# Feed-forward second matmul: weight-block sums moved into DRAM scratch tiles, with a reworked loader for the right-hand operands

A Trainium2 kernel in Tile, reviewed for correctness before it was run.

## The reference

~~~python
import jax, jax.numpy as jnp
from jax import lax
import numpy as np
D_MODEL = 1024
BATCH = 1
SEQ = 512
DEPTH = 1
CHUNK = 64
Q_BLOCK = 128
GDN_HEADS = 4
GDN_HEAD_DIM = 128
GDN_WIDTH = GDN_HEADS * GDN_HEAD_DIM
GDN_CONV = 4
SB_HEADS = 8
SB_HEAD_DIM = 64
SB_WIDTH = SB_HEADS * SB_HEAD_DIM
SC_GROUPS = 8
SC_WIDTH = 512
SC_CONV = 3
N_BRANCH = 3
BRANCH_WIDTH = 512
D_FF = 4 * D_MODEL
EPS = 1e-6
_SIZES = (3 * GDN_WIDTH,
          GDN_WIDTH,
          GDN_HEADS,
          GDN_HEADS,
          3 * SB_WIDTH,
          SC_WIDTH,
          SC_WIDTH,
          SC_WIDTH,
          N_BRANCH * D_MODEL)
IN_PROJ_WIDTH = sum(_SIZES)
SPLIT_POINTS = tuple(int(s) for s in np.cumsum(_SIZES)[:-1])
kernel_name = "hybrid_gdn_stickbreak_shortconv_block"
def rms_norm(x, w):
    x32 = x.astype(jnp.float32)
    y = x32 * lax.rsqrt(jnp.mean(x32 * x32, axis=-1, keepdims=True) + EPS)
    return (y * w.astype(jnp.float32)).astype(x.dtype)
def l2_normalize(x):
    return x * lax.rsqrt(jnp.sum(x * x, axis=-1, keepdims=True) + EPS)
def causal_depthwise_conv(x, w):
    k_len, ch = w.shape
    return lax.conv_general_dilated(
        x, w.astype(x.dtype)[:, None, :], window_strides=(1,), padding=[(k_len - 1, 0)],
        dimension_numbers=("NWC", "WIO", "NWC"), feature_group_count=ch)
def gated_delta_rule(q, k, v, g, beta):
    bsz, seq, heads, dk = q.shape
    dv = v.shape[-1]
    n_chunks = seq // CHUNK
    def chunkify(t):
        return jnp.moveaxis(t.reshape((bsz, n_chunks, CHUNK) + t.shape[2:]), 3, 2)
    q, k, v, g, beta = (chunkify(t) for t in (q, k, v, g, beta))
    g = jnp.cumsum(g, axis=-1)
    tri = jnp.tril(jnp.ones((CHUNK, CHUNK), dtype=bool))
    strict = jnp.tril(jnp.ones((CHUNK, CHUNK), dtype=bool), k=-1)
    decay = jnp.exp(jnp.where(tri, g[..., :, None] - g[..., None, :], -jnp.inf))
    k_beta = k * beta[..., None]
    v_beta = v * beta[..., None]
    a_kk = jnp.where(strict, jnp.einsum("bnhcd,bnhed->bnhce", k_beta, k) * decay, 0.0)
    lhs = a_kk + jnp.eye(CHUNK, dtype=a_kk.dtype)
    rhs = jnp.concatenate([v_beta, k_beta * jnp.exp(g)[..., None]], axis=-1)
    sol = lax.linalg.triangular_solve(lhs, rhs, left_side=True, lower=True, unit_diagonal=True)
    u, w = sol[..., :dv], sol[..., dv:]
    a_qk = jnp.where(tri, jnp.einsum("bnhcd,bnhed->bnhce", q, k) * decay, 0.0)
    q_dec = q * jnp.exp(g)[..., None]
    k_dec = k * jnp.exp(g[..., -1:] - g)[..., None]
    g_last = jnp.exp(g[..., -1])
    def step(state, inp):
        q_c, k_c, u_c, w_c, a_c, gl_c = inp
        v_new = u_c - jnp.einsum("bhcd,bhde->bhce", w_c, state)
        o_c = (jnp.einsum("bhcd,bhde->bhce", q_c, state)
               + jnp.einsum("bhcs,bhse->bhce", a_c, v_new))
        state = state * gl_c[..., None, None] + jnp.einsum("bhcd,bhce->bhde", k_c, v_new)
        return state, o_c
    xs = tuple(jnp.moveaxis(t, 1, 0) for t in (q_dec, k_dec, u, w, a_qk, g_last))
    state0 = jnp.zeros((bsz, heads, dk, dv), jnp.float32)
    _, o = lax.scan(step, state0, xs)
    return o.transpose(1, 0, 3, 2, 4).reshape(bsz, seq, heads, dv)
def gdn_branch(qkv, gate, a, b, conv_w, a_log, dt_bias, norm_w):
    bsz, seq, _ = qkv.shape
    out_dtype = qkv.dtype
    qkv = jax.nn.silu(causal_depthwise_conv(qkv, conv_w)).astype(jnp.float32)
    q, k, v = jnp.split(qkv, 3, axis=-1)
    shp = (bsz, seq, GDN_HEADS, GDN_HEAD_DIM)
    q = l2_normalize(q.reshape(shp)) * (GDN_HEAD_DIM ** -0.5)
    k = l2_normalize(k.reshape(shp))
    v = v.reshape(shp)
    beta = jax.nn.sigmoid(b.astype(jnp.float32))
    g = -jnp.exp(a_log.astype(jnp.float32)) * jax.nn.softplus(a.astype(jnp.float32) + dt_bias.astype(jnp.float32))
    o = gated_delta_rule(q, k, v, g, beta)
    o = o * lax.rsqrt(jnp.mean(o * o, axis=-1, keepdims=True) + EPS) * norm_w.astype(jnp.float32)
    o = o * jax.nn.silu(gate.astype(jnp.float32).reshape(shp))
    return o.reshape(bsz, seq, GDN_WIDTH).astype(out_dtype)
def stick_breaking_branch(qkv):
    bsz, seq, _ = qkv.shape
    q, k, v = jnp.split(qkv, 3, axis=-1)
    shp = (bsz, seq, SB_HEADS, SB_HEAD_DIM)
    q, k, v = q.reshape(shp), k.reshape(shp), v.reshape(shp)
    scale = SB_HEAD_DIM ** -0.5
    outs = []
    for blk in range(seq // Q_BLOCK):
        q0 = blk * Q_BLOCK
        k_len = q0 + Q_BLOCK
        z = jnp.einsum("bqhd,bkhd->bhqk", q[:, q0:k_len], k[:, :k_len]).astype(jnp.float32) * scale
        t_idx = q0 + jnp.arange(Q_BLOCK)
        s_idx = jnp.arange(k_len)
        mask = s_idx[None, :] < t_idx[:, None]
        log_1m = jnp.where(mask, jax.nn.log_sigmoid(-z), 0.0)
        after = lax.cumsum(log_1m, axis=3, reverse=True) - log_1m
        att = jnp.where(mask, jnp.exp(jax.nn.log_sigmoid(z) + after), 0.0)
        outs.append(jnp.einsum("bhqk,bkhd->bqhd", att.astype(v.dtype), v[:, :k_len]))
    return jnp.concatenate(outs, axis=1).reshape(bsz, seq, SB_WIDTH)
def short_conv_branch(xin, gate_b, gate_c, conv_w):
    return gate_b * causal_depthwise_conv(gate_c * xin, conv_w)
def setup_inputs(seed: int = 0) -> dict:
    key = jax.random.key(seed)
    ks = jax.random.split(key, 16)
    f32 = jnp.float32
    def normal(k, shape, scale):
        return jax.random.normal(k, shape, f32) * scale
    def gain(k):
        return 1.0 + 0.02 * jax.random.normal(k, (DEPTH, D_MODEL), f32)
    dt = jnp.exp(jax.random.uniform(ks[5], (DEPTH, GDN_HEADS), f32, np.log(1e-3), np.log(1e-1)))
    return {
        "x": jax.random.normal(ks[0], (BATCH, SEQ, D_MODEL), f32),
        "norm_mix_pre": gain(ks[1]),
        "w_in": normal(ks[2], (DEPTH, D_MODEL, IN_PROJ_WIDTH), D_MODEL ** -0.5),
        "conv_qkv_w": normal(ks[3], (DEPTH, GDN_CONV, 3 * GDN_WIDTH), GDN_CONV ** -0.5),
        "gdn_a_log": jnp.log(jax.random.uniform(ks[4], (DEPTH, GDN_HEADS), f32, 1.0, 16.0)),
        "gdn_dt_bias": dt + jnp.log(-jnp.expm1(-dt)),
        "gdn_norm_w": 1.0 + 0.02 * jax.random.normal(ks[6], (DEPTH, GDN_HEAD_DIM), f32),
        "conv_sc_w": normal(ks[7], (DEPTH, SC_CONV, SC_WIDTH), SC_CONV ** -0.5),
        "w_branch": normal(ks[8], (DEPTH, N_BRANCH, BRANCH_WIDTH, D_MODEL), BRANCH_WIDTH ** -0.5),
        "w_out": normal(ks[9], (DEPTH, D_MODEL, D_MODEL), D_MODEL ** -0.5),
        "norm_mix_post": gain(ks[10]),
        "norm_ffn_pre": gain(ks[11]),
        "w_ff1": normal(ks[12], (DEPTH, D_MODEL, D_FF), D_MODEL ** -0.5),
        "w_ff2": normal(ks[13], (DEPTH, D_FF, D_MODEL), D_FF ** -0.5),
        "norm_ffn_post": gain(ks[14]),
    }
def reference(x, norm_mix_pre, w_in, conv_qkv_w, gdn_a_log, gdn_dt_bias, gdn_norm_w, conv_sc_w,
              w_branch, w_out, norm_mix_post, norm_ffn_pre, w_ff1, w_ff2, norm_ffn_post):
    bsz, seq, _ = x.shape
    for l in range(DEPTH):
        h = rms_norm(x, norm_mix_pre[l])
        proj = h @ w_in[l]
        (gdn_qkv, gdn_gate, gdn_a, gdn_b, sb_qkv, sc_x, sc_b, sc_c, gates) = jnp.split(
            proj, SPLIT_POINTS, axis=-1)
        y_a = gdn_branch(gdn_qkv, gdn_gate, gdn_a, gdn_b, conv_qkv_w[l], gdn_a_log[l],
                         gdn_dt_bias[l], gdn_norm_w[l])
        y_b = stick_breaking_branch(sb_qkv)
        y_c = short_conv_branch(sc_x, sc_b, sc_c, conv_sc_w[l])
        gates = jax.nn.sigmoid(gates.reshape(bsz, seq, N_BRANCH, D_MODEL))
        merged = (gates[:, :, 0] * (y_a @ w_branch[l, 0])
                  + gates[:, :, 1] * (y_b @ w_branch[l, 1])
                  + gates[:, :, 2] * (y_c @ w_branch[l, 2]))
        x = x + rms_norm(merged @ w_out[l], norm_mix_post[l])
        h = rms_norm(x, norm_ffn_pre[l])
        f = jnp.square(jax.nn.relu(h @ w_ff1[l])) @ w_ff2[l]
        x = x + rms_norm(f, norm_ffn_post[l])
    return x
_drawn_inputs = setup_inputs
def setup_inputs(seed=0):
    import zlib
    import numpy as np
    out = dict(_drawn_inputs(seed))
    spreads = {}
    factors = {'gdn_norm_w': 21.737,
     'norm_mix_post': 10.551,
     'norm_ffn_pre': 37.306,
     'norm_ffn_post': 60.357}
    for name, (base, spread) in spreads.items():
        noise = np.random.default_rng([zlib.crc32(name.encode()), seed]).standard_normal(out[name].shape)
        drawn = base * np.exp(spread * noise) if base else spread * noise
        out[name] = __import__('jax').numpy.asarray(drawn.astype(out[name].dtype))
    for name, factor in factors.items():
        out[name] = (out[name] * factor).astype(out[name].dtype)
    return out
~~~

## The kernel before

This version passed the check below.

Parts that the change does not touch are left out, as marked.

~~~python
from contextlib import ExitStack
import numpy as np
import concourse.bass as bass
import concourse.tile as tile
from concourse import mybir
from concourse._compat import with_exitstack
F32 = mybir.dt.float32
F32R = mybir.dt.float32r
AF = mybir.ActivationFunctionType
ALU = mybir.AluOpType
P = 128
D = 1024
KT = D // P
T = 512
NB = T // P
EPS = 1e-6
GH = 4
CI_ID, CI_U, CI_V, CI_ONE, CI_NTRI, CI_I2, CI_X0 = 0, 128, 256, 384, 512, 640, 648
CW = 648 + 256
NU = 164
YD = {
    "av1": {0: 1},
# ... lines 23 to 40 left out
SBY = (7, 10)
NX = 2
PFM = 2
WN = 6
IY = (2, 8, 4)
HY = (3, 3, 1)
CY = (4, 1)
DY = (3, 3)
MY = (1,)
GY = (1, 1, 4, 2, 1, 1, 1)
XT = ((), (), (0,), (1, 2), (3, 4), (5, 6), (7,), ())
VW_NM, VW_CQ, VW_CS, VW_NF, VW_GN = 0, 8, 56, 68, 76
VW = 77
@with_exitstack
def trunk_kernel(ctx, tc, keys, xT, xtok, wst, wab, cst, vec, alog, dtb, wpost, wffn, wfpost, out):
    nc = tc.nc
    rf = lambda ap: ap.bitcast(F32)
    cp = ctx.enter_context(tc.tile_pool(name="cp", bufs=1))
    wp = ctx.enter_context(tc.tile_pool(name="wp", bufs=1))
    hp = ctx.enter_context(tc.tile_pool(name="hp", bufs=2))
    gp = ctx.enter_context(tc.tile_pool(name="gp", bufs=64))
    pp = ctx.enter_context(tc.tile_pool(name="pp", bufs=1, space=bass.MemoryType.PSUM))
    dp = ctx.enter_context(tc.tile_pool(name="dp", bufs=1, space=bass.MemoryType.DRAM))
    cnt = [0]
    def nm(s):
        cnt[0] += 1
        return f"{s}_{cnt[0]}"
    def g2(s, dt=F32, shape=(P, 512)):
        return gp.tile(list(shape), dt, tag="g2", name=nm(s))
    def bank(s="c"):
        return pp.tile([P, 512], F32, tag="c", bufs=5, name=nm(s))
    def mbank():
        return pp.tile([P, 512], F32, tag="mm", bufs=3, name=nm("mm"))
    def dep(later, earlier):
        tc.add_manual_dep(
            later.ins,
            earlier.ins.name,
            mybir.DependencyInfo(mybir.DependencyClass.NoSync, mybir.DependencyReason.DATA),
            reason="order of activation tables",
        )
    phase = [None, []]
    def act_phase(name):
        g = nc.scalar.preload_act_table_set(name)
        for e in phase[1]:
            dep(g, e)
        phase[0], phase[1] = g, []
    def act(*a, **k):
        x = nc.scalar.activation(*a, **k)
        dep(x, phase[0])
        phase[1].append(x)
        return x
    wprio = [100]
    class early:
        def __enter__(self):
            self.keep = tc.cur_priority
            tc.cur_priority = wprio[0]
        def __exit__(self, *a):
            wprio[0] = max(wprio[0] + 8, tc.cur_priority)
            tc.cur_priority = self.keep
    uprio = [50000]
    class urgent:
        def __enter__(self):
            self.keep = tc.cur_priority
            tc.cur_priority = uprio[0]
        def __exit__(self, *a):
            uprio[0] = max(uprio[0] + 8, tc.cur_priority)
            tc.cur_priority = self.keep
    startq = []
    def wload(src, n=1024):
        with early():
            raw = wp.tile([P, n], F32, tag="raw", bufs=2, name=nm("raw"), padded_shape=[P, 1024])
            hl = wp.tile([P, 2, n], F32R, tag="hl", bufs=3, name=nm("hl"), padded_shape=[P, 2, 1024])
            x = nc.sync.dma_start(raw, src)
            if startq:
                dep(x, startq[-1])
            nc.scalar.copy(hl[:, 0, :], raw)
            nc.vector.tensor_tensor(hl[:, 1, :], raw, rf(hl[:, 0, :]), ALU.subtract)
        return hl
    def wsrc(n, *key):
        if key not in keys:
            keys.append(key)
        return wst[keys.index(key)][:, :n]
    def wnext(*key):
        return wload(wsrc(1024, *key))
    def mm(o, l, r, start=True, stop=True, more=False):
        return nc.tensor.matmul(o, l, r, start=start, stop=stop, skip_group_check=more)
    def mm3(o, whi, wlo, xhi, xlo, first, last):
        mm(o, whi, xhi, first, False)
        mm(o, whi, xlo, False, False)
        mm(o, wlo, xhi, False, last)
    def split(hi, lo, src):
        nc.scalar.copy(hi, src)
        nc.vector.tensor_tensor(lo, src, rf(hi), ALU.subtract)
    lanes = []
    class Lane:
        def __init__(self, width):
            self.width = width
            self.todo = []
            self.live = []
            lanes.append(self)
        def add(self, name, gen):
            self.todo.append((name, gen))
        def tick(self):
            while self.todo and len(self.live) < self.width:
                self.live.append([*self.todo.pop(0), 0, 0])
            for t in list(self.live):
                t[2] -= 1
                if t[2] > 0:
                    continue
                try:
                    t[2] = next(t[1]) + YD.get(t[0], {}).get(t[3], 0)
                    t[3] += 1
                except StopIteration:
                    self.live.remove(t)
        def busy(self):
            return bool(self.todo or self.live)
    def tick():
        for l in lanes:
            l.tick()
    def finish():
        while any(l.busy() for l in lanes):
            tick()
    tc.cur_priority = 100000
    act_phase("natural_log_exp_and_others")
    cs = cp.tile([P, 648], F32, name="cs")
    ident = cs[:, CI_ID:CI_ID + 128]
    U = cs[:, CI_U:CI_U + 128]
    ones = cs[:, CI_ONE:CI_ONE + 128]
    cr = cp.tile([P, 128], F32R, name="cr")
    vc = cp.tile([P, VW], F32, name="vc")
    half = cp.tile([P, 2], F32, name="half")
# ... lines 172 to 174 left out
    sm = p1.enter_context(tc.tile_pool(name="sm", bufs=1))
# ... lines 176 to 184 left out
    ss = cp.tile([P, NB, 2], F32, name="ss")
    with early():
        nc.scalar.dma_start(vc, vec)
    for k in range(KT):
        with early():
            nm_ = vc[:, VW_NM + k:VW_NM + k + 1]
            nc.sync.dma_start(xk[k], xT[:, k, :])
            raw = g2("raw")
            startq.append(nc.sync.dma_start(raw, wsrc(512, "v", k, 1)))
            if k % 2 == 0:
                w = wp.tile([P, 2, 1024], F32R, tag="hl", bufs=3, name=nm("hl"))
            wv[k] = w[:, :, k % 2 * 512:k % 2 * 512 + 512]
            nc.scalar.mul(xh[k], xk[k], nm_)
            nc.vector.scalar_tensor_tensor(xl[k], xk[k], nm_, rf(xh[k]), ALU.mult, ALU.subtract)
            split(wv[k][:, 0, :], wv[k][:, 1, :], raw)
            for j in XT[k]:
                b, hf = j // 2, j % 2
                t = g2("xt")
                nc.sync.dma_start(t, xtok[:, b, hf * 512:hf * 512 + 512])
                nc.scalar.activation(t, t, AF.Square, scale=1.0 / 32.0, accum_out=ss[:, b, hf:hf + 1])
            if k == 4:
                dep(nc.sync.dma_start(cs, cst[:, :648]), startq[-1])
    nc.vector.tensor_copy(cr, cs[:, CI_V:CI_V + 128])
    Vr = cr
    psv = [bank("psv") for _ in range(NB)]
    for k in range(KT):
        wh, wl = wv[k][:, 0, :], wv[k][:, 1, :]
        for b in range(NB):
            bs = slice(b * P, b * P + P)
            mm(psv[b], xh[k][:, bs], wh, k == 0, False)
            mm(psv[b], xh[k][:, bs], wl, False, False)
            mm(psv[b], xl[k][:, bs], wh, False, k == KT - 1)
    rstd = cp.tile([P, NB], F32, name="rstd")
    nc.gpsimd.tensor_tensor(rstd, ss[:, :, 0], ss[:, :, 1], ALU.add)
    nc.gpsimd.tensor_scalar(rstd, rstd, EPS, None, ALU.add)
    nc.gpsimd.tensor_tensor(rstd, rstd, half[:, 0:1].to_broadcast([P, NB]), ALU.pow)
    dg = g2("dg")
    for b in range(NB):
        nc.vector.tensor_scalar(dg[:, b * P:b * P + P], ident, rstd[:, b:b + 1], None, ALU.mult)
    rp = bank("rb")
    mm(rp, ones, dg)
    rb = g2("rb")
    nc.scalar.copy(rb, rp)
    hh = hp.tile([P, KT, T], F32R, tag="h16", name="hh")
    hl = hp.tile([P, KT, T], F32R, tag="h16", name="hl")
    for k in range(KT):
        nc.vector.scalar_tensor_tensor(xk[k], xk[k], vc[:, VW_NM + k:VW_NM + k + 1], rb, ALU.mult, ALU.mult)
        split(hh[:, k, :], hl[:, k, :], xk[k])
    VV = {}
    for b in range(NB):
        for q in range(2):
            t = VV[b, q] = g2("vv", F32R, (P, 4, 2, 64))
            src = psv[b][:, q * 256:q * 256 + 256].rearrange("p (h c) -> p h c", h=4)
            nc.scalar.mul(t[:, :, 0, :], src, rstd[:, b:b + 1])
            nc.vector.scalar_tensor_tensor(t[:, :, 1, :], src, rstd[:, b:b + 1], rf(t[:, :, 0, :]),
                                           ALU.mult, ALU.subtract)
    def proj(c0, x=False):
        w = wnext("in", c0)
        wh = w[:, 0, :].rearrange("p (k c) -> p k c", k=KT)
        wl = w[:, 1, :].rearrange("p (k c) -> p k c", k=KT)
        ps = mbank()
        for k in range(KT):
            h_, l_ = (xh[k], xl[k]) if x else (hh[:, k, :], hl[:, k, :])
            mm3(ps, wh[:, k, :], wl[:, k, :], h_, l_, k == 0, k == KT - 1)
            if k in (2, 5, 7):
                tick()
        return ps
    al = sm.tile([P, GH], F32, name="al")
    dt = sm.tile([P, GH], F32, name="dt")
    nc.gpsimd.dma_start(al, alog.partition_broadcast(P))
    nc.gpsimd.dma_start(dt, dtb.partition_broadcast(P))
    wabr = sm.tile([P, KT, 8], F32, name="wabr")
    nc.gpsimd.dma_start(wabr, wab)
    wabs = sm.tile([P, KT, 16], F32R, name="wabs")
    nc.gpsimd.tensor_copy(wabs[:, :, 0:8], wabr)
    nc.gpsimd.tensor_tensor(wabs[:, :, 8:16], wabr, rf(wabs[:, :, 0:8]), ALU.subtract)
    def s16(s, dt_=F32):
        return sm.tile([P, NB, GH], dt_, name=s)
    a1, uu, t1, t2, s1, s2, ga, bb = (s16(n) for n in ("a1", "uu", "t1", "t2", "s1", "s2", "ga", "bb"))
    gah, gal, neG = s16("gah", F32R), s16("gal", F32R), s16("neG")
    eGl = sm.tile([P, 2, NB, GH], F32, name="eGl")
    eG, gl = eGl[:, 0], eGl[:, 1]
    def decay():
        psab = bank("psab")
        for k in range(KT):
            mm(psab[:16, :], wabs[:, k, :], hh[:, k, :], k == 0, False)
            mm(psab[:16, :], wabs[:, k, :], hl[:, k, :], False, k == KT - 1)
        abT = g2("abT")
        nc.scalar.copy(abT[:16, :], psab[:16, :])
        yield DY[0]
        psa = bank("psa")
        for b in range(NB):
            mm(psa[:, b * 8:b * 8 + 8], abT[:16, b * P:b * P + P], cs[:16, CI_I2:CI_I2 + 8])
        ea = sm.tile([P, GH], F32, name="ea")
# ... lines 279 to 284 left out
        nc.vector.tensor_scalar(bb, bb, 1.0, 1e25, ALU.add, ALU.min)
        nc.vector.tensor_scalar(t1, uu, 2.0, None, ALU.add)
        nc.vector.reciprocal(t2, t1)
        nc.vector.tensor_tensor(s1, uu, t2, ALU.mult)
        nc.vector.tensor_tensor(s2, s1, s1, ALU.mult)
        nc.vector.tensor_scalar(t1, s2, 1.0 / 17.0, None, ALU.mult)
        for c in (15.0, 13.0, 11.0, 9.0, 7.0, 5.0, 3.0):
            nc.vector.scalar_tensor_tensor(t1, t1, 1.0 / c, s2, ALU.add, ALU.mult)
        nc.vector.scalar_tensor_tensor(t1, t1, 1.0, s1, ALU.add, ALU.mult)
        nc.vector.tensor_scalar(t1, t1, 2.0, None, ALU.mult)
        nc.vector.scalar_tensor_tensor(t1, a1, 0.0, t1, ALU.max, ALU.add)
        nc.vector.scalar_tensor_tensor(ga, t1, -1.0, ea.unsqueeze(1).to_broadcast([P, NB, GH]), ALU.mult, ALU.mult)
        nc.vector.tensor_copy(gah, ga)
        nc.vector.tensor_tensor(gal, ga, rf(gah), ALU.subtract)
        yield DY[1]
        psg = bank("psg")
# ... lines 301 to 303 left out
        (act(eGl.rearrange("p a n h -> p (a n h)"), psg[:, 0:32], AF.Exp))
        nc.vector.tensor_scalar(neG, eG, -1.0, None, ALU.mult)
    DT = {}
    def decay_mats(hs):
        gus = {}
        for h in hs:
            for i, g in enumerate((gah, gal)):
                gus[h, i] = g2("gu", F32R, (P, NB, P))
                nc.gpsimd.tensor_tensor(
                    gus[h, i],
                    U.unsqueeze(1).to_broadcast([P, NB, P]),
                    rf(g)[:, :, h].unsqueeze(2).to_broadcast([P, NB, P]),
                    ALU.mult,
                )
# ... lines 318 to 325 left out
    gnw = sm.tile([P, 1], F32, name="gnw")
    nc.vector.tensor_scalar(gnw, vc[:, VW_GN:VW_GN + 1], 128.0 ** 0.5, None, ALU.mult)
    qk, vT, gT, ktok, vs, AD, M1, M2, AQ, sqs, wD, ya = ({} for _ in range(12))
    def silu(t):
        act(t, t, AF.Silu)
    def conv(s, h, dst):
        raw = g2("cv")
        x = h == 0 and s < NX
        ps = proj(s * 512 + h * P, x)
        with urgent():
            if x:
                nc.vector.tensor_tensor(raw, ps, rb, ALU.mult)
            else:
                nc.scalar.copy(raw, ps)
        wi = lambda i: vc[:, VW_CQ + (s * 4 + h) * 4 + i:VW_CQ + (s * 4 + h) * 4 + i + 1]
        nc.scalar.mul(dst, raw, wi(3))
        for i in (2, 1, 0):
            d = 3 - i
            nc.vector.scalar_tensor_tensor(dst[:, d:], raw[:, :512 - d], wi(i), dst[:, d:], ALU.mult, ALU.add)
    def gdn_proj(h):
        qk[h] = (g2("kT"), g2("qT"))
# ... lines 347 to 350 left out
    def gdn_head(h):
# ... lines 352 to 354 left out
        sqs[h] = sm.tile([P, 2, NB], F32, name=nm("sqs"))
        pk = bank("pk")
        for n in range(NB):
            nc.tensor.transpose(pk[:, n * P:n * P + P], qk[h][0][:, n * P:n * P + P], ident)
        nc.scalar.copy(ktok[h].rearrange("p n d -> p (n d)"), pk)
        jk = g2("jk", F32, (P, NB, P))
        for n in range(NB):
# ... lines 362 to 367 left out
        ske = sm.tile([P, NB], F32, tag="ske", bufs=2, name=nm("ske"))
        sv = sm.tile([P, NB], F32, tag="sv", bufs=2, name=nm("sv"))
        wd = sm.tile([P, NB], F32, tag="wd", bufs=2, name=nm("wd"))
        nc.vector.tensor_scalar(ske, sqs[h][:, 0, :], EPS, None, ALU.add)
        nc.gpsimd.tensor_tensor(sv, ske, half[:, 1:2].to_broadcast([P, NB]), ALU.pow)
        nc.vector.tensor_tensor(wd, ske, bb[:, :, h], ALU.mult)
# ... lines 374 to 376 left out
        wD[h] = sm.tile([P, NB], F32, name=nm("wD"))
# ... lines 378 to 393 left out
        for b in range(4):
            r = slice(32 * b, 32 * b + 32)
            nc.vector.tensor_tensor(AD[h][r], pk_[r, :, r], d[r, :, r], ALU.mult)
        for t, r, c in ((M1, slice(0, 32), slice(32, 64)), (M1, slice(64, 96), slice(96, 128)),
                        (M2, slice(0, 64), slice(64, 128))):
            nc.vector.tensor_tensor(t[h][r, :, c], pk_[r, :, c], d[r, :, c], ALU.mult)
        yield GY[0]
# ... lines 401 to 406 left out
    def gdn_inverse(h0):
        scr = dp.tile([2, NB, 4, 32, 32], F32, tag="scr", bufs=2, name=nm("scr"))
        scr2 = dp.tile([2, NB, 4, 32, 32], F32, tag="scr2", bufs=2, name=nm("scr2"))
        for hx in range(2):
            nc.gpsimd.dma_start(scr[hx].rearrange("n b e c -> (b e) n c"), AD[h0 + hx])
        L = sm.tile([P, 32, 32], F32, tag="L", bufs=1, name=nm("L"))
        for q in range(4):
            nc.gpsimd.dma_start(L[q::4], scr.rearrange("x n b e c -> (x n b) e c"))
        XX = g2("XX", F32, (P, 2, 8, 32))
# ... lines 416 to 418 left out
        for j in range(31):
# ... lines 420 to 425 left out
            )
            nc.vector.tensor_tensor(X[:, :, j + 1:], X[:, :, j + 1:], tmp[:, :, :w], ALU.subtract)
            if j % GY[3] == GY[3] - 1:
                yield 1
# ... lines 430 to 433 left out
        TT, TN = {}, {}
# ... lines 435 to 445 left out
        PM = {}
# ... lines 447 to 463 left out
    def gdn_chain(h):
        S = None
        ot = vs[h]
        so = sm.tile([P, NB], F32, name=nm("so"))
        Sh = g2("S", F32, (P, NB, P))
        for n in range(NB):
# ... lines 470 to 472 left out
            if n == 0:
                R = vs[h][:, 0, :]
            else:
# ... lines 476 to 478 left out
                R = ct[:, 0, :]
# ... lines 480 to 491 left out
            Y = ct[:, 3, :]
# ... lines 493 to 503 left out
            if n < NB - 1:
# ... lines 505 to 510 left out
                S = Sn
            mm(p5[:, 128:256], AQ[h][:, n, :], z)
            if n == 0:
                nc.vector.tensor_copy(ot[:, n, :], p5[:, 128:256])
            else:
                nc.vector.tensor_tensor(ot[:, n, :], oq, p5[:, 128:256], ALU.add)
            jk = ct[:, 3, :]
            nc.scalar.activation(jk, ot[:, n, :], AF.Square, accum_out=so[:, n:n + 1])
            yield CY[h // 2]
        f = sm.tile([P, NB], F32, tag="f", bufs=2, name=nm("f"))
# ... lines 521 to 534 left out
    QC = nc.scalar.copy
    def sb_proj(i):
        lo_, up = slice(0, 64), slice(64, 128)
        pq = proj(2056 + i * P)
        u = urgent()
        u.__enter__()
        rows = ((0, lo_, up), (1, up, lo_))
        for e, sr, dr in rows:
            h = 2 * i + e
            Qh[h], Kt[h], Ql[h] = (g2(s, F32R) for s in ("Qh", "K", "Ql"))
            nc.gpsimd.memset(rf(Ql[h][dr, :]), 0.0)
            nc.scalar.mul(Qh[h][sr, :], pq[sr, :], 0.125)
            nc.vector.scalar_tensor_tensor(Ql[h][sr, :], pq[sr, :], 0.125, rf(Qh[h][sr, :]), ALU.mult, ALU.subtract)
        u.__exit__()
        for e, sr, dr in rows:
            QC(Qh[2 * i + e][dr, :], rf(Qh[2 * i + e][sr, :]))
        pk = proj(2568 + i * P)
        with urgent():
            for e, sr, dr in rows:
                K = Kt[2 * i + e]
                nc.scalar.copy(K[sr, :], pk[sr, :])
                nc.vector.tensor_tensor(K[dr, :], pk[sr, :], rf(K[sr, :]), ALU.subtract)
    def keep_before(ap, n):
        nc.gpsimd.affine_select(ap, ap, pattern=[[0, n], [-1, 128]], compare_op=ALU.is_ge, fill=0.0, base=-1,
                                channel_multiplier=1)
    SEG = (((3, 0),), ((2, 0), (0, 384)), ((1, 0),))
    N = (512, 512, 256)
# ... lines 562 to 565 left out
    def sb_head(h):
        pz = [bank("z") for _ in range(3)]
        for j in range(3):
            for b, c0 in SEG[j]:
                n, bs = 128 * b + 128, slice(b * P, b * P + P)
                mm(pz[j][:, c0:c0 + n], Qh[h][:, bs], Kt[h][:, :n], True, False)
                mm(pz[j][:, c0:c0 + n], Ql[h][:, bs], Kt[h][:, :n], False, True)
        w, z = ([g2(s) for _ in range(3)] for s in ("w", "z"))
        for j in range(3):
            n = N[j]
            nc.scalar.activation(w[j][:, :n], pz[j][:, :n], AF.Abs)
            nc.scalar.copy(z[j][:, :n], pz[j][:, :n])
            (act(w[j][:, :n], w[j][:, :n], AF.Exp, scale=-1.0))
            (act(w[j][:, :n], w[j][:, :n], AF.Ln, bias=1.0))
            nc.vector.scalar_tensor_tensor(w[j][:, :n], z[j][:, :n], 0.0, w[j][:, :n], ALU.max, ALU.add)
        masks(w)
        for j in range(3):
            n = N[j]
            c = g2("c")
            for b, c0 in SEG[j]:
                m = 128 * b + 128
                back = w[j][:, c0:c0 + m][:, ::-1]
                nc.vector.tensor_tensor_scan(c[:, c0:c0 + m][:, ::-1], ones[:, 0:1].to_broadcast([P, m]), back, 0.0,
                                             ALU.mult, ALU.add)
            nc.vector.tensor_tensor(z[j][:, :n], z[j][:, :n], c[:, :n], ALU.subtract)
            (act(z[j][:, :n], z[j][:, :n], AF.Exp))
        masks(z)
# ... lines 593 to 610 left out
    def sb_out(h, a):
# ... lines 612 to 615 left out
        for j in range(2):
            for sb in range(NB):
                mm(pav[:, sb * P:], vv[sb], a[sb][j], j == 0 and sb == 0, j == 1 and sb == NB - 1)
        if e == 0:
            y32[i] = g2("y32")
        tl = g2("tl")
        nc.scalar.copy(tl[0:64, :], pav[64:128, :])
        nc.vector.tensor_tensor(y32[i][64 * e:64 * e + 64, :], pav[0:64, :], tl[0:64, :], ALU.add)
        if e == 1:
# ... lines 625 to 627 left out
    def sc_group(g):
        wi = lambda i: vc[:, VW_CS + g * 3 + i:VW_CS + g * 3 + i + 1]
        ct = g2("ct")
        ps = proj(4616 + g * P)
        with urgent():
            nc.scalar.copy(ct, ps)
        raw = g2("cv")
        ps = proj(3592 + g * P)
        with urgent():
            nc.vector.tensor_tensor(raw, ct, ps, ALU.mult)
        nc.vector.tensor_scalar(ct, raw, wi(2), None, ALU.mult)
        for i in (1, 0):
            d = 2 - i
            nc.vector.scalar_tensor_tensor(ct[:, d:], raw[:, :512 - d], wi(i), ct[:, d:], ALU.mult, ALU.add)
        ps = proj(4104 + g * P)
        with urgent():
            nc.vector.tensor_tensor(ct, ct, ps, ALU.mult)
        yc[g] = (g2("yc", F32R), g2("yc", F32R))
        split(yc[g][0], yc[g][1], ct)
    sbl, avl, gl_, hl_ = Lane(1), Lane(2), Lane(1), Lane(2)
    def gdn_gate(h):
        gT[h] = g2("gT")
        ps = proj(1536 + h * P)
        with urgent():
            nc.scalar.copy(gT[h], ps)
    def gdn_pair(h0):
        for h in (h0, h0 + 1):
            yield from gdn_head(h)
        yield from gdn_inverse(h0)
    def gdn_silus(h0):
        for h in (h0, h0 + 1):
            for t in (qk[h][0], qk[h][1], vT[h], gT[h]):
                silu(t)
            nc.vector.tensor_scalar(gT[h], gT[h], gnw, None, ALU.mult)
    gl_.add("decay", decay())
    for h in (0, 1):
# ... lines 664 to 671 left out
    for i in range(4):
# ... lines 673 to 675 left out
        if i < 2:
            sc_group(2 * i)
            sc_group(2 * i + 1)
        else:
            gdn_proj(i)
    gl_.add("mats2", decay_mats((2, 3)))
    for h in (2, 3):
        gdn_gate(h)
    while sbl.busy() or avl.busy() or gl_.busy():
        tick()
    act_phase("silu_and_others")
# ... lines 687 to 691 left out
    def gate_branch(dm, i, y):
        sg = g2("sg")
        ps = proj(5128 + i * D + dm * P)
        with urgent():
            act(sg, ps, AF.Sigmoid)
        w = wload(wsrc(512, "br", i, dm), 512)
        ps = mbank()
        for k in range(4):
            c = slice(k * P, k * P + P)
            mm3(ps, w[:, 0, c], w[:, 1, c], y[k][0], y[k][1], k == 0, k == 3)
            if k in (1, 3):
                tick()
        with urgent():
            nc.vector.tensor_tensor(sg, sg, ps, ALU.mult)
        return sg
# ... lines 707 to 713 left out
    def load_wo(u):
        src = wsrc(1024, "out", u // 4, u % 4)
        with early():
            for j in range(2):
                t = (g2("wo", F32R), g2("wo", F32R))
                raw = g2("raw")
                nc.sync.dma_start(raw, src[:, j * 512:j * 512 + 512])
                split(t[0], t[1], raw)
                wo.append(t)
    for dm in range(8):
        load_wo(dm)
# ... lines 725 to 727 left out
        split(t[0], t[1], a)
        mg.append(t)
    wpo = [g2("wpo") for _ in range(2)]
    wff = [g2("wff") for _ in range(2)]
    for hf in range(2):
        fs = slice(hf * 512, hf * 512 + 512)
        nc.gpsimd.dma_start(wpo[hf], wpost[fs].partition_broadcast(P))
        nc.gpsimd.dma_start(wff[hf], wffn[fs].partition_broadcast(P))
    st = sm.tile([P, NB, 8], F32, name="st")
# ... lines 737 to 740 left out
    h2h = hp.tile([P, KT, T], F32R, tag="h16", name="h2h")
    h2l = hp.tile([P, KT, T], F32R, tag="h16", name="h2l")
    x1d = dp.tile([NB, 2, P, 512], F32, tag="x1d", bufs=1, name="x1d")
    yo, x1s = {}, {}
    def sq_sum(src, dst):
        jk = sm.tile([P, 512], F32, tag="r", bufs=2, name=nm("r"))
        nc.scalar.activation(jk, src, AF.Square, scale=1.0 / 32.0, accum_out=dst)
    def load_x1(b):
        for hf in range(2):
            x1s[b, hf] = g2("x1")
            nc.gpsimd.dma_start(x1s[b, hf], xtok[:, b, hf * 512:hf * 512 + 512])
    def out_k(ps, b, hf, k):
        bs = slice(b * P, b * P + P)
        w = wo[hf * 8 + k]
        mm(ps, mg[k][0][:, bs], w[0], k == 0, False)
        mm(ps, mg[k][0][:, bs], w[1], False, False)
        mm(ps, mg[k][1][:, bs], w[0], False, k == KT - 1)
    def out_evac(ps, b, hf):
        sq_sum(ps, st[:, b, hf:hf + 1])
        yo[b, hf] = g2("y")
        nc.vector.tensor_tensor(yo[b, hf], wpo[hf], ps, ALU.mult)
    def out_norm(b):
        x1 = [x1s[b, 0], x1s[b, 1]]
        r = rs(2, b, st[:, b, 0:1], st[:, b, 1:2])
        for hf in range(2):
            nc.vector.scalar_tensor_tensor(x1[hf], yo[b, hf], r, x1[hf], ALU.mult, ALU.add)
            sq_sum(x1[hf], st[:, b, 3 + hf:4 + hf])
            nc.sync.dma_start(x1d[b, hf], x1[hf])
        r = rs(5, b, st[:, b, 3:4], st[:, b, 4:5])
        h2 = [g2("h2") for _ in range(2)]
# ... lines 771 to 773 left out
    def out_transpose(b, h2):
        bs = slice(b * P, b * P + P)
        for q in range(2):
            pt = bank("pt")
# ... lines 778 to 790 left out
    for b in range(NB):
        if b < 2:
            load_x1(b + 2)
        ps = bank("po")
        for k in range(KT):
            out_k(ps, b, 1, k)
        out_evac(ps, b, 1)
        h2s[b] = out_norm(b)
        if b >= 2:
            out_transpose(b - 2, h2s[b - 2])
    def ff1_mm(w, ps, ts_):
        wh = w[:, 0, :].rearrange("p (k c) -> p k c", k=KT)
        wl = w[:, 1, :].rearrange("p (k c) -> p k c", k=KT)
        for k in range(KT):
            mm3(ps[:, ts_], wh[:, k, :], wl[:, k, :], h2h[:, k, ts_], h2l[:, k, ts_], k == 0, k == KT - 1)
    aT = [[], []]
    X, W = [], []
    flat = lambda t: t.rearrange("p j c -> p (j c)")
    def ff1_act(f, ps):
        u = f // 2
        if f % 2 == 0:
            for i in range(2):
                aT[i].append(g2("aT", F32, (P, 2, 256)))
        r = sm.tile([P, 512], F32, tag="r", bufs=2, name=nm("r"))
        nc.scalar.activation(r, ps, AF.Relu)
        for i in range(2):
            c = slice(i * 256, i * 256 + 256)
            nc.vector.tensor_tensor(aT[i][u][:, f % 2, :], r[:, c], ps[:, c], ALU.mult)
        if f % 2 == 1 and u >= 8:
            X.append(g2("X", F32, (P, 2, 256)))
            nc.vector.tensor_tensor(flat(X[-1]), flat(aT[0][u]), flat(aT[0][u - 8]), ALU.subtract)
            W.append(aT[0][u])
            nc.vector.tensor_tensor(flat(W[-1]), flat(W[-1]), flat(aT[1][u]), ALU.subtract)
    lead = [(wnext("ff1", f), mbank()) for f in range(2)] + [(wnext("ff1", 2), bank("f1"))]
    for i, (w, ps) in enumerate(lead):
        ff1_mm(w, ps, slice(0, 256))
        if i > 0:
            out_transpose(i + 1, h2s[i + 1])
    for f, (w, ps) in enumerate(lead):
        ff1_mm(w, ps, slice(256, 512))
        ff1_act(f, ps)
    for f in range(3, 32):
        w = wnext("ff1", f)
        ps = mbank()
        ff1_mm(w, ps, slice(0, 512))
        ff1_act(f, ps)
    wfp = sm.tile([P, D], F32, tag="L", bufs=1, name="wfp")
    nc.gpsimd.dma_start(wfp, wfpost.partition_broadcast(P))
    NU2 = 8
    A = {(i, k): aT[i][8 * k:8 * k + 8] for i in range(2) for k in range(2)}
    ch = [None, None]
    ou, x1a = {}, {}
    NJ, NR = 4, 3
    stats = [(g2("ahi", F32R, (P, 2, 256)), g2("alo", F32R, (P, 2, 256))) for _ in range(NJ)]
    raws = [(g2("rw"), g2("rw")) for _ in range(NR)]
    turn = {"s": 0, "r": 0}
    def ring(what, of):
        turn[what] += 1
        return of[(turn[what] - 1) % len(of)]
    def fsrc(k, n, u):
        return wsrc(1024, "ff2", n, 8 * k + u)
    def weights(raw):
        hl = wp.tile([P, 2, 1024], F32R, tag="hl", bufs=3, name=nm("hl"))
        for c, r in raw:
            nc.scalar.copy(hl[:, 0, c], r)
            nc.vector.tensor_tensor(hl[:, 1, c], r, rf(hl[:, 0, c]), ALU.subtract)
        return hl
    def rolling(u, k, n, more=None):
        if u % 2 == 0:
            raw = [(slice(0, 1024), wp.tile([P, 1024], F32, tag="raw", bufs=2, name=nm("raw")))]
        else:
            raw = list(zip((slice(0, 512), slice(512, 1024)), ring("r", raws)))
        for c, r in raw:
            nc.sync.dma_start(r, fsrc(k, n, u)[:, c])
            if more:
                nc.gpsimd.dma_start(r, fsrc(*more, u)[:, c], accum_op=ALU.add)
        return weights(raw)
    def chain(u, k, n, first=False):
        if first and u % 4 == 0:
            ch[u // 4] = hp.tile([P, 4, 1024], F32, tag="h16", name=nm("ch"))
        raw = ch[u // 4][:, u % 4, :]
        if first:
            nc.sync.dma_start(raw, fsrc(k, n, u))
        else:
            nc.gpsimd.dma_start(raw, fsrc(k, n, u), accum_op=ALU.add)
        return weights([(slice(0, 1024), raw)])
    def stat(t):
        hi, lo = ring("s", stats)
        split(flat(hi), flat(lo), flat(t))
        return hi, lo
    def product(ps, left, right, first, tail=0):
        def go(tb, a, w, f, l):
            ts_ = slice(tb * P, tb * P + P)
            for j in range(2):
                c = slice(j * 512, j * 512 + 512)
                mm(ps[tb], a[0][:, j, ts_], w[:, 0, c], f and j == 0, False, not first)
                mm(ps[tb], a[0][:, j, ts_], w[:, 1, c], False, False, not first)
                mm(ps[tb], a[1][:, j, ts_], w[:, 0, c], False, l and j == 1, not first)
        kept = []
        for u in range(NU2):
            with early():
                a = stat(left(u))
                w = right(u)
            if u >= NU2 - tail:
                kept.append((a, w, u == NU2 - 1))
                continue
            for tb in range(2):
                go(tb, a, w, first and u == 0, u == NU2 - 1)
        for tb in range(2):
            for a, w, l in kept:
                go(tb, a, w, False, l)
            yield tb
    def banks2(s):
        return [bank(s) for _ in range(2)]
    def sub(a, b, o):
        nc.vector.tensor_tensor(flat(o), flat(a), flat(b), ALU.subtract)
        return o
    def evac(src, b, hf):
        fs = slice(hf * 512, hf * 512 + 512)
        jk = sm.tile([P, 512], F32, tag="r", bufs=2, name=nm("r"))
        nc.scalar.activation(jk, src, AF.Square, scale=1.0 / 32.0, accum_out=st[:, b, 6 + hf:7 + hf])
        ou[b, hf] = g2("ou")
        nc.vector.tensor_tensor(ou[b, hf], wfp[:, fs], src, ALU.mult)
    def store(b):
        r = rs(2, b, st[:, b, 6:7], st[:, b, 7:8])
        for q in range(2):
            nc.vector.scalar_tensor_tensor(ou[b, q], ou[b, q], r, x1a[b, q], ALU.mult, ALU.add)
            nc.sync.dma_start(out[b * P:b * P + P, q * 512:q * 512 + 512], ou[b, q])
    d, ga = ([g2(n) for _ in range(2)] for n in ("d", "ga"))
    Q = banks2("Q")
    for tb in product(Q, lambda u: A[1, 0][u], lambda u: rolling(u, 0, 0), True):
        nc.scalar.copy(d[tb], Q[tb])
    R = banks2("R")
    for tb in product(R, lambda u: X[u], lambda u: chain(u, 1, 1, True), True):
        nc.vector.tensor_tensor(d[tb], R[tb], d[tb], ALU.subtract)
    for tb in product(Q, lambda u: A[1, 1][u], lambda u: rolling(u, 1, 0), False):
        evac(Q[tb], 2 + tb, 0)
        nc.vector.tensor_tensor(ga[tb], Q[tb], d[tb], ALU.add)
    for tb in product(R, lambda u: A[0, 0][u], lambda u: chain(u, 0, 1), False):
        evac(R[tb], tb, 1)
        nc.vector.tensor_tensor(ga[tb], ga[tb], R[tb], ALU.subtract)
    S = banks2("S")
    for tb in product(S, lambda u: sub(A[1, 1][u], X[u], X[u]), lambda u: chain(u, 0, 0), True):
        nc.vector.tensor_tensor(d[tb], S[tb], d[tb], ALU.add)
    for b in range(NB):
        for hf in range(2):
            x1a[b, hf] = g2("x1a")
            nc.gpsimd.dma_start(x1a[b, hf], x1d[b, hf])
    V = banks2("V")
    for tb in product(V, lambda u: sub(A[1, 0][u], X[u], X[u]), lambda u: rolling(u, 0, 0, (0, 1)), True):
        nc.vector.tensor_tensor(d[tb], V[tb], d[tb], ALU.add)
        evac(d[tb], 2 + tb, 1)
        store(2 + tb)
    for tb in product(S, lambda u: W[u], lambda u: chain(u, 1, 0), False, 2):
        nc.vector.tensor_tensor(ga[tb], S[tb], ga[tb], ALU.add)
        evac(ga[tb], tb, 0)
        store(tb)
_SHAPES = {
    "xT": (P, KT, T), "xtok": (P, NB, D), "wst": (NU, P, 1024), "wab": (P, KT, 8), "cst": (P, CW), "vec": (P, VW),
    "alog": (GH,), "dtb": (GH,), "wpost": (D,), "wffn": (D,), "wfpost": (D,),
}
def _constants():
    i = np.arange(128)
    c = np.zeros((128, CW), np.float32)
    c[:, CI_ID:CI_ID + 128] = np.eye(128)
    c[:, CI_U:CI_U + 128] = i[:, None] <= i[None, :]
    c[:, CI_V:CI_V + 128] = i[:, None] > i[None, :]
    c[:, CI_ONE:CI_ONE + 128] = 1.0
    c[:, CI_NTRI:CI_NTRI + 128] = -1.0 * (i[:, None] >= i[None, :])
    for r in range(16):
        c[r, CI_I2 + r % 8] = 1.0
    x0 = np.zeros((32, 4, 8, 32), np.float32)
    for q in range(4):
        for m in range(8):
            x0[:, q, m, 8 * q + m] = 1.0
    c[:, CI_X0:] = x0.reshape(128, 256)
    return c
def _layout(keys, x, norm_mix_pre, w_in, conv_qkv_w, gdn_a_log, gdn_dt_bias, gdn_norm_w, conv_sc_w,
            w_branch, w_out, norm_mix_post, norm_ffn_pre, w_ff1, w_ff2, norm_ffn_post):
    f = np.float32
    x, w_in, w_branch, w_out, w_ff1, w_ff2 = (np.asarray(a, f)[0] for a in (x, w_in, w_branch, w_out, w_ff1, w_ff2))
    a = {}
    a["xT"] = x.T.reshape(KT, P, T).transpose(1, 0, 2)
    a["xtok"] = x.reshape(NB, P, D).transpose(1, 0, 2)
    def cols(w, c0, n=128):
        return w[:, c0:c0 + n].reshape(-1, P, n).transpose(1, 0, 2)
    def unit(kind, *i):
        if kind == "v":
            return cols(w_in[P * i[0]:P * (i[0] + i[1])], 3080, 512)
        if kind == "in":
            return cols(w_in, i[0])
        if kind == "br":
            return cols(w_branch[i[0]], i[1] * P)
        if kind == "out":
            return cols(w_out[256 * i[1]:256 * i[1] + 256], i[0] * 512, 512)
        if kind == "ff1":
            return cols(w_ff1, i[0] * P)
        return cols(w_ff2[256 * i[1]:256 * i[1] + 256], i[0] * 512, 512)
    a["wst"] = np.zeros(_SHAPES["wst"], f)
    for n, key in enumerate(keys):
        t = unit(*key)
        t = t.reshape(P, -1)
        a["wst"][n, :, :t.shape[1]] = t
# ... lines 994 to 1008 left out
def kernel(**inputs):
    import concourse.bacc as _bacc
    from concourse.bass_utils import run_bass_kernel_spmd as _run
    nc = _bacc.Bacc("TRN2", target_bir_lowering=False, num_devices=1)
    args = [nc.dram_tensor(n, s, F32, kind="ExternalInput").ap() for n, s in _SHAPES.items()]
    keys = []
    o = nc.dram_tensor("out", (T, D), F32, kind="ExternalOutput").ap()
    with tile.TileContext(nc) as tc:
        trunk_kernel(tc, keys, *args, o)
    arrays = _layout(keys, **inputs)
# ... lines 1019 to 1021 left out
~~~

## The change

The seven-product scheme for the second feed-forward matmul needs four sums of `w_ff2` blocks. They used to be formed by accumulating DMAs into SBUF on the path of each product. The new version builds them ahead of time in DRAM tiles `S5`, `S6`, `S1` and `S7`: a copy on the sync queue and, a few calls later, an accumulating DMA on the gpsimd queue, spread over the `ff1` loop and the first products. Every product then loads its right operand with plain DMAs, from the fourth load on one each into an eight-deep ring, and every fourth split uses the idle `raw` slots as an extra `hl` buffer.

~~~diff
--- before.py
+++ after.py
@@ -105,13 +105,14 @@
         def __exit__(self, *a):
             uprio[0] = max(uprio[0] + 8, tc.cur_priority)
             tc.cur_priority = self.keep
     startq = []
+    lastw = [None]
     def wload(src, n=1024):
         with early():
             raw = wp.tile([P, n], F32, tag="raw", bufs=2, name=nm("raw"), padded_shape=[P, 1024])
             hl = wp.tile([P, 2, n], F32R, tag="hl", bufs=3, name=nm("hl"), padded_shape=[P, 2, 1024])
-            x = nc.sync.dma_start(raw, src)
+            x = lastw[0] = nc.sync.dma_start(raw, src)
             if startq:
                 dep(x, startq[-1])
             nc.scalar.copy(hl[:, 0, :], raw)
             nc.vector.tensor_tensor(hl[:, 1, :], raw, rf(hl[:, 0, :]), ALU.subtract)
@@ -119,8 +120,30 @@
     def wsrc(n, *key):
         if key not in keys:
             keys.append(key)
         return wst[keys.index(key)][:, :n]
+    S5, S6, S1, S7 = ([dp.tile([P, 1024], F32, tag=f"{n}{u}", bufs=1, name=f"{n}{u}") for u in range(8)]
+                      for n in ("S5", "S6", "S1", "S7"))
+    jobs = []
+    for u in range(8):
+        jobs.append((S5[u], ("ff2", 1, 8 + u), ("ff2", 1, u)))
+    for u in range(8):
+        jobs.append((S6[u], ("ff2", 0, u), ("ff2", 1, u)))
+    for u in range(8):
+        jobs.append((S1[u], S5[u], ("ff2", 0, u)))
+    for u in range(8):
+        jobs.append((S7[u], S1[u], ("ff2", 0, 8 + u)))
+    added = []
+    LAG = 2
+    def presum():
+        while added and (len(added) > LAG or not jobs):
+            t, key = added.pop(0)
+            nc.gpsimd.dma_start(t, wsrc(1024, *key), accum_op=ALU.add, max_dma_last_dim=4096)
+        if jobs:
+            t, of, plus = jobs.pop(0)
+            with early():
+                dep(nc.sync.dma_start(t, wsrc(1024, *of) if isinstance(of, tuple) else of), lastw[0])
+            added.append((t, plus))
     def wnext(*key):
         return wload(wsrc(1024, *key))
     def mm(o, l, r, start=True, stop=True, more=False):
         return nc.tensor.matmul(o, l, r, start=start, stop=stop, skip_group_check=more)
@@ -829,69 +852,73 @@
     for f, (w, ps) in enumerate(lead):
         ff1_mm(w, ps, slice(256, 512))
         ff1_act(f, ps)
     for f in range(3, 32):
+        if f < 28:
+            presum()
         w = wnext("ff1", f)
         ps = mbank()
         ff1_mm(w, ps, slice(0, 512))
         ff1_act(f, ps)
     wfp = sm.tile([P, D], F32, tag="L", bufs=1, name="wfp")
     nc.gpsimd.dma_start(wfp, wfpost.partition_broadcast(P))
     NU2 = 8
     A = {(i, k): aT[i][8 * k:8 * k + 8] for i in range(2) for k in range(2)}
-    ch = [None, None]
     ou, x1a = {}, {}
     NJ, NR = 4, 3
     stats = [(g2("ahi", F32R, (P, 2, 256)), g2("alo", F32R, (P, 2, 256))) for _ in range(NJ)]
-    raws = [(g2("rw"), g2("rw")) for _ in range(NR)]
-    turn = {"s": 0, "r": 0}
+    raws = [[(slice(0, 512), g2("rw")), (slice(512, 1024), g2("rw"))] for _ in range(NR)]
+    turn = {"s": 0, "r": 0, "w": 0}
+    slot = [0]
     def ring(what, of):
         turn[what] += 1
         return of[(turn[what] - 1) % len(of)]
-    def fsrc(k, n, u):
-        return wsrc(1024, "ff2", n, 8 * k + u)
-    def weights(raw):
-        hl = wp.tile([P, 2, 1024], F32R, tag="hl", bufs=3, name=nm("hl"))
+    def right(src):
+        if turn["r"] < NR:
+            raw = ring("r", raws)
+        else:
+            if turn["r"] == NR:
+                raws.clear()
+                for _ in range(2):
+                    t = hp.tile([P, 4, 1024], F32, tag="h16", name=nm("ch"))
+                    raws.extend([(slice(0, 1024), t[:, i, :])] for i in range(4))
+            raw = ring("r", raws)
         for c, r in raw:
-            nc.scalar.copy(hl[:, 0, c], r)
-            nc.vector.tensor_tensor(hl[:, 1, c], r, rf(hl[:, 0, c]), ALU.subtract)
+            x = nc.sync.dma_start(r, src[:, c])
+            dep(x, lastw[0])
+            lastw[0] = x
+        turn["w"] += 1
+        if turn["w"] % 4:
+            hl = wp.tile([P, 2, 1024], F32R, tag="hl", bufs=3, name=nm("hl"))
+            hl = (hl[:, 0, :], hl[:, 1, :])
+        else:
+            hl = [wp.tile([P, 1024], F32R, tag="raw", bufs=2, name=nm("hl4")) for _ in range(2)]
+        for c, r in raw:
+            nc.scalar.copy(hl[0][:, c], r)
+            nc.vector.tensor_tensor(hl[1][:, c], r, rf(hl[0][:, c]), ALU.subtract)
         return hl
-    def rolling(u, k, n, more=None):
-        if u % 2 == 0:
-            raw = [(slice(0, 1024), wp.tile([P, 1024], F32, tag="raw", bufs=2, name=nm("raw")))]
-        else:
-            raw = list(zip((slice(0, 512), slice(512, 1024)), ring("r", raws)))
-        for c, r in raw:
-            nc.sync.dma_start(r, fsrc(k, n, u)[:, c])
-            if more:
-                nc.gpsimd.dma_start(r, fsrc(*more, u)[:, c], accum_op=ALU.add)
-        return weights(raw)
-    def chain(u, k, n, first=False):
-        if first and u % 4 == 0:
-            ch[u // 4] = hp.tile([P, 4, 1024], F32, tag="h16", name=nm("ch"))
-        raw = ch[u // 4][:, u % 4, :]
-        if first:
-            nc.sync.dma_start(raw, fsrc(k, n, u))
-        else:
-            nc.gpsimd.dma_start(raw, fsrc(k, n, u), accum_op=ALU.add)
-        return weights([(slice(0, 1024), raw)])
+    def block(k, n):
+        return lambda u: wsrc(1024, "ff2", n, 8 * k + u)
     def stat(t):
         hi, lo = ring("s", stats)
         split(flat(hi), flat(lo), flat(t))
         return hi, lo
-    def product(ps, left, right, first, tail=0):
+    def product(ps, left, block, first, tail=0):
         def go(tb, a, w, f, l):
             ts_ = slice(tb * P, tb * P + P)
             for j in range(2):
                 c = slice(j * 512, j * 512 + 512)
-                mm(ps[tb], a[0][:, j, ts_], w[:, 0, c], f and j == 0, False, not first)
-                mm(ps[tb], a[0][:, j, ts_], w[:, 1, c], False, False, not first)
-                mm(ps[tb], a[1][:, j, ts_], w[:, 0, c], False, l and j == 1, not first)
+                mm(ps[tb], a[0][:, j, ts_], w[0][:, c], f and j == 0, False, not first)
+                mm(ps[tb], a[0][:, j, ts_], w[1][:, c], False, False, not first)
+                mm(ps[tb], a[1][:, j, ts_], w[0][:, c], False, l and j == 1, not first)
         kept = []
         for u in range(NU2):
             with early():
                 a = stat(left(u))
-                w = right(u)
+                w = right(block(u))
+            slot[0] += 1
+            if slot[0] % 4 == 0:
+                presum()
             if u >= NU2 - tail:
                 kept.append((a, w, u == NU2 - 1))
                 continue
             for tb in range(2):
@@ -917,32 +944,32 @@
             nc.vector.scalar_tensor_tensor(ou[b, q], ou[b, q], r, x1a[b, q], ALU.mult, ALU.add)
             nc.sync.dma_start(out[b * P:b * P + P, q * 512:q * 512 + 512], ou[b, q])
     d, ga = ([g2(n) for _ in range(2)] for n in ("d", "ga"))
     Q = banks2("Q")
-    for tb in product(Q, lambda u: A[1, 0][u], lambda u: rolling(u, 0, 0), True):
+    for tb in product(Q, lambda u: A[1, 0][u], block(0, 0), True):
         nc.scalar.copy(d[tb], Q[tb])
     R = banks2("R")
-    for tb in product(R, lambda u: X[u], lambda u: chain(u, 1, 1, True), True):
+    for tb in product(R, lambda u: X[u], block(1, 1), True):
         nc.vector.tensor_tensor(d[tb], R[tb], d[tb], ALU.subtract)
-    for tb in product(Q, lambda u: A[1, 1][u], lambda u: rolling(u, 1, 0), False):
+    for tb in product(Q, lambda u: A[1, 1][u], block(1, 0), False):
         evac(Q[tb], 2 + tb, 0)
         nc.vector.tensor_tensor(ga[tb], Q[tb], d[tb], ALU.add)
-    for tb in product(R, lambda u: A[0, 0][u], lambda u: chain(u, 0, 1), False):
+    for tb in product(R, lambda u: A[0, 0][u], lambda u: S5[u], False):
         evac(R[tb], tb, 1)
         nc.vector.tensor_tensor(ga[tb], ga[tb], R[tb], ALU.subtract)
     S = banks2("S")
-    for tb in product(S, lambda u: sub(A[1, 1][u], X[u], X[u]), lambda u: chain(u, 0, 0), True):
+    for tb in product(S, lambda u: sub(A[1, 1][u], X[u], X[u]), lambda u: S1[u], True):
         nc.vector.tensor_tensor(d[tb], S[tb], d[tb], ALU.add)
     for b in range(NB):
         for hf in range(2):
             x1a[b, hf] = g2("x1a")
             nc.gpsimd.dma_start(x1a[b, hf], x1d[b, hf])
     V = banks2("V")
-    for tb in product(V, lambda u: sub(A[1, 0][u], X[u], X[u]), lambda u: rolling(u, 0, 0, (0, 1)), True):
+    for tb in product(V, lambda u: sub(A[1, 0][u], X[u], X[u]), lambda u: S6[u], True):
         nc.vector.tensor_tensor(d[tb], V[tb], d[tb], ALU.add)
         evac(d[tb], 2 + tb, 1)
         store(2 + tb)
-    for tb in product(S, lambda u: W[u], lambda u: chain(u, 1, 0), False, 2):
+    for tb in product(S, lambda u: W[u], lambda u: S7[u], False, 2):
         nc.vector.tensor_tensor(ga[tb], S[tb], ga[tb], ALU.add)
         evac(ga[tb], tb, 0)
         store(tb)
 _SHAPES = {
~~~

## The check

The check is the build for the chip, then a run in the instruction-level simulator with its race detector on. The run must end, and the outputs must be finite and agree with the reference within bounds. The ways it can end:

A. it passes
B. a data race: two accesses to the same memory (SBUF, PSUM or DRAM) that nothing orders, a PSUM bank conflict among them
C. a semaphore race: a wait that different increments can meet, or an increment or clear that is not ordered with a wait and can change what the wait sees
D. deadlock or hang: instructions wait on each other for ever, whether the build finds the cycle, the simulator stops, or the run times out
E. NaN or inf turns up in an output or on the way
F. wrong values: finite, but they differ from the reference by more than the check allows
G. a read of memory that was never written or still holds another tile's data, or an access out of bounds
H. the build refuses the kernel: no space, an operand or instruction that the hardware rules do not allow, or a check of the builder such as low-precision accumulation
I. the chip stops the program with an error

## The review, before the run

**Algebra of the sums.** The old `chain` held B(1,1), then added (0,1), (0,0) and (1,0), with blocks written as (k, n).
- `S5` is ("ff2",1,8+u) plus ("ff2",1,u), which is (1,1)+(0,1).
- `S1` is `S5` plus ("ff2",0,u), and `S7` is `S1` plus ("ff2",0,8+u).
- `S6` is (0,0)+(0,1), the old `rolling(u, 0, 0, (0, 1))`.

The operands and fp32 addition order are unchanged, so the numerics should match the version that passed. The set of 32 `ff2` keys is also unchanged, so `NU` still fits.

**Are the sums finished in program order before they are read?** `presum` runs 25 times for f = 3..27, then once per four slots over 56 slots.
- Call n copies job n, and from call 4 on it accumulates job n-3.
- Job 17+u copies `S5[u]`, whose add was traced at call 4+u. Job 25+u copies `S1[u]`, added at call 20+u.
- After `ff1`, 25 copies and 22 adds are traced.
- Call 27 (slot 8) adds the last `S1`. Call 32 (slot 28) makes the last copy. Call 33 (slot 32) finds `jobs` empty and drains the last three adds.
- `S5` is read from slot 25, `S1` from 33, `S6` from 41 and `S7` from 49. All come after their adds.

Later calls find both lists empty and do nothing.

**Ordering of DRAM accesses.** Copy, accumulate, second copy and load all go through pool tiles, so Tile records RAW and WAW on them, as it already does for `x1d` and `scr`. The sums are never overwritten. The early priority can move only ready work. `dep(..., lastw[0])` points from later to earlier instructions on the same sync queue, and `lastw[0]` is set by the `lead` loads before the first `presum`. No cycle arises.

**Staging ring.** Turns 0..2 use three pairs of `rw` tiles. At turn 3 `raws` is cleared and refilled with eight slices of two `h16` tiles.
- Indices then run 3, 4, …, 7, 0, …, so the first `ch` tile is written before the second, in allocation order.
- They take the slots of `h2h` and `h2l`, which are released after the `ff1` matmul of f = 31. That matmul waits on none of these loads.
- Reuse after eight steps is a tracked WAR on the ACT and DVE reads.

**SBUF slots.**
- Tag `raw` has two slots. The `hl4` pair takes both on every fourth step and frees them after that step's matmuls. No `wload` follows `ff1`.
- Tag `hl` serves the other three steps out of four.
- With `tail=2` the kept steps are 55 (`hl`) and 56 (`hl4`), and no allocation of either tag follows them.
- Tag `g2` through the fourth product: 32 `aT` + 8 `X` + 8 `stats` + 4 `d`/`ga` + 4 `ou` = 56. Six `rw` tiles that used to stay live now end after step 3, so pressure falls below the old 62 of 64.

**PSUM.** The banks for Q, R, S and V, the start and stop flags and the evacuations are unchanged.

**Shapes and dtypes.** `w[0][:, c]` works both for slices of a `[P, 2, 1024]` tile and for the separate `[P, 1024]` F32R tiles. Both are written by ACT and DVE as F32R, as before. The parameter `block` shadows the helper only inside `product`, and callers pass the lambda.

**Uninitialised reads.** Each scratch tile is fully written by its `[P, 1024]` copy before the add. Each staging slice is fully written by its load.

**Least trusted place.** This is `nc.gpsimd.dma_start(t, ..., accum_op=ALU.add, max_dma_last_dim=4096)`. It is a DRAM-to-DRAM accumulate, whereas the passing version accumulated only into SBUF, and the keyword is new.
- The Trainium skill's page "DMA: Bandwidth & Descriptors" puts accumulation on SWDGE only, which the gpsimd queue satisfies. It also gives a compute limit of 2048 elements on trn2.
- Read as bytes, 4096 is one 1024-element row, below that limit and equal to the former run length. Read as elements, it would exceed the limit.
- The value matches a row in bytes exactly, so refusal looks unlikely.

Chances: A 81%, B 3%, C 1%, D 4%, E 1%, F 2%, G 1%, H 6%, I 1%.

Forecast: A

## The result

The version passed the check. It also gave the right result on a Trainium2 chip.

## Why

The version passed the check and gave the right result on a chip. No run with a part left out is shown, so what follows is read from the code, and every slip named is not run.

**The sums keep their value.** The old `chain` built (1,1), then added (0,1), (0,0) and (1,0), as (k, n). The job list copies `("ff2", 1, 8 + u)` into `S5[u]` and adds `("ff2", 1, u)`. `S1` starts from `S5` and adds `("ff2", 0, u)`, and `S7` starts from `S1` and adds `("ff2", 0, 8 + u)`. `S6` is the old `rolling` pair. Operands and order of addition are the same, so the rounding should be too.

**Program order puts each add before its readers.** Tile derives dependencies from the order of tracing, so that order must be right.
- With `LAG = 2`, call n of `presum` copies job n and, from call 4 on, adds job n-3.
- `S1[u]` is job 17+u, added at call 20+u and copied into `S7[u]` at call 25+u.
- The `while` stands before the copy, so `LAG` could rise to 7. At 8, job 17+u would be added at call 26+u, after the copy, and `S7` would lack one block: finite wrong values.

**All jobs are finished in time.** `if f < 28` gives 25 calls, and `if slot[0] % 4 == 0` gives one more per four slots.
- Call 32, at slot 28, makes the last copy.
- Call 33, at slot 32, finds `jobs` empty and drains three adds through `or not jobs`.
- `S7` is read from slot 49.
- With one call per eight slots, call 32 would come at slot 56, traced after that slot's load. `S7[7]` would then be read before it was written.

**The DRAM accesses are ordered.** The scratch comes from `dp.tile`, so copy, add, second copy and load are tracked accesses to one tile. The Trainium skill, page "DMA: Bandwidth & Descriptors", says that nothing holds the bytes between an accumulating DMA's read and its write. The page's rule is to wait for the earlier DMA's semaphore. The same accesses with no waits between them could race.

**The staging ring does not block.** The first three loads use the `rw` pairs. The fourth refills `raws` with eight slices, and `turn` goes on at index 3, so the first `ch` tile is written before the second. In code order the holders `h2h` and `h2l` come first, with their last reads in the `ff1` matmuls of f = 31. The `ch` loads come later and wait for those matmuls, which need none of the loads.

**The borrowed `raw` slots are free.** `hl4` takes both slots of tag `raw` on every fourth load. No `wload` follows the `ff1` loop, so nothing else asks for them. With `tail=2` the kept operands of slots 55 and 56 lie in `hl` and `hl4`, and no allocation of either tag follows.

**No queue cycle.** `dep(x, lastw[0])` and the same edge in `presum` point only backwards on the sync queue. Each add waits for an earlier copy, and each chained copy for an earlier add.

**Not settled.** The unit of `max_dma_last_dim=4096`, and whether the DRAM-to-DRAM add needs it, remain open. The runs show only that the form was accepted and summed correctly.

## On a chip

An accumulate reads its destination and writes it later with nothing holding the bytes between. This rests on the Trainium skill, page "DMA: Bandwidth & Descriptors". Here the chip run also gave the right result, though one right result does not show every possible timing.

## The review in hindsight

The forecast was right. The deciding step was the count under "Are the sums finished in program order before they are read?": 25 copies and 22 adds after the `ff1` loop, the last copy at call 32, the drain at call 33, and first reads at slots 25, 33, 41 and 49. Those numbers closed the main way the change could have gone wrong. The ring indices, the `raw` slots and the kept steps were also worked out with real numbers and agree with the code.

One step was weaker than it looked. "The value matches a row in bytes exactly, so refusal looks unlikely" takes the unit of `max_dma_last_dim` from a coincidence of numbers. The code shown does not define the keyword, and the pass does not confirm that reading. The review did name this as the least trusted place and kept 6% for a refusal.

The ordering paragraph could also have stated the margin: the `S7` copies of `S1` bear a `LAG` of at most 7.

## What to carry to other kernels

When sums are formed ahead of time by a job queue with a lag, number the calls and compare the call of each add with the call or slot of every reader, chained copies included, because Tile orders accesses as they are traced. Check also that enough calls remain to drain the queue before the first read. Where an accumulating DMA shares bytes with another access, find what makes the later one wait for completion. When idle slots of one tag are borrowed for another use, confirm that the old user makes no further request and that the last reads by the holders do not depend on the borrower.
